# A change to a kernel

A Trainium2 kernel in Tile. Each change is traced through the code before it is run; then its result is given, and at the end why.

## The inputs

From the reference program:

~~~python
D_MODEL = 1024
BATCH = 1
SEQ = 1024
DEPTH = 2
HEAD_DIM = 64
N_RWKV_HEADS = 8
D_RWKV = N_RWKV_HEADS * HEAD_DIM
N_DIFF_HEADS = 4
D_DIFF = N_DIFF_HEADS * 2 * HEAD_DIM
DECAY_LORA = 64
AAA_LORA = 64
GATE_LORA = 128
RWKV_COLS = 3 * D_RWKV + DECAY_LORA + AAA_LORA + GATE_LORA
AB_COLS = RWKV_COLS + 3 * D_DIFF
RWKV_GN_EPS = 64e-5
ROPE_THETA = 500000.0
ROPE_DIM = HEAD_DIM // 4
Q_BLOCK = 128
CHUNK = 128
GMLP_GROUPS = 8
D_GMLP = D_MODEL
D_FF = 2816
CONV_W = 3
N_AB = (DEPTH + 1) // 2
N_C = DEPTH // 2
DEEPNORM_ALPHA = (2 * DEPTH) ** 0.25
DEEPNORM_BETA = (8 * DEPTH) ** -0.25
kernel_name = 'hybrid_rwkv7_diffattn_gmlp_convffn'
~~~

The reference program's inputs, by name, type and shape:

~~~text
x: float32 [1, 1024, 1024]
ab_w_in: float32 [1, 1024, 3328]
ab_shift_mu: float32 [1, 1792]
ab_w0: float32 [1, 512]
ab_w2: float32 [1, 64, 512]
ab_a0: float32 [1, 512]
ab_a2: float32 [1, 64, 512]
ab_g2: float32 [1, 128, 512]
ab_k_k: float32 [1, 512]
ab_k_a: float32 [1, 512]
ab_r_k: float32 [1, 8, 64]
ab_lnx_g: float32 [1, 512]
ab_lnx_b: float32 [1, 512]
ab_lam_q1: float32 [1, 64]
ab_lam_k1: float32 [1, 64]
ab_lam_q2: float32 [1, 64]
ab_lam_k2: float32 [1, 64]
ab_subln_g: float32 [1, 128]
ab_w_out: float32 [1, 1024, 1024]
c_w_in: float32 [1, 1024, 2048]
c_b_in: float32 [1, 2048]
c_ln_g: float32 [1, 1024]
c_ln_b: float32 [1, 1024]
c_w_s: float32 [1, 8, 128, 128]
c_b_s: float32 [1, 8, 128]
c_w_out: float32 [1, 1024, 1024]
ln1_g: float32 [2, 1024]
ln1_b: float32 [2, 1024]
ffn_w_up: float32 [2, 1024, 5632]
ffn_conv_w: float32 [2, 3, 2816]
ffn_conv_b: float32 [2, 2816]
ffn_w_down: float32 [2, 2816, 1024]
ln2_g: float32 [2, 1024]
ln2_b: float32 [2, 1024]
~~~

## The kernel

This version passes the check below. Parts that the changes do not touch are left out, as marked.

~~~python
import math
from contextlib import ExitStack, nullcontext
from itertools import chain, islice
import numpy as np
import concourse.bass as bass
import concourse.tile as tile
from concourse import mybir
PD = [2, 4, 6]
NSTD = int("3")
ROLL = (NSTD + 1) // 2
SQP = [1, 4]
CH = [2, 2, 2, 2, 2, 1]
CHL = int("3")
LP = [0, 3, 4]
PA = [999, 999, 999]
NE = int("5")
LNA = [0, 1, 2, 3, 4, 5, 6, 7]
LNV = [3, 5, 7]
AQ = [0]
AQC = [5]
WLO = "".split(",")
IDV = [9]
WLD = "-,A22,-,-,-,S1+S2".split(",")
DL = int("5")
MN = int("0")
LE = int("1")
FP = int("1")
HA = int("0")
LOV = "T1,T4"
LOG = "T1,T2,B22"
GRES = int("4")
# ... lines 32 to 34 left out
AF = mybir.ActivationFunctionType
ALU = mybir.AluOpType
PSUM = bass.MemoryType.PSUM
DRAM = bass.MemoryType.DRAM
P = 128
D = 1024
S = 1024
KT = D // P
HW = 512
NH = S // HW
FF = 2816
NFT = FF // P
NBANK = dict(zip(("pj", "sc", "at", "ch"), [2, 2, 2, 2]))
ALPHA = 4 ** 0.25
class Ring:
    def __init__(self, tiles):
        self.tiles, self.i = list(tiles), -1
    def __call__(self):
        self.i = (self.i + 1) % len(self.tiles)
        return self.tiles[self.i]
def cut(ts):
    return [t[:, i:i + HW] for t in ts for i in range(0, S, HW)]
class Builder:
    def __init__(self, tc, ctx, a):
# ... lines 59 to 62 left out
        self.const = ent(tc.tile_pool(name="const", bufs=1))
        self.wp = ent(tc.tile_pool(name="wp", bufs=2))
        self.xp = ent(tc.tile_pool(name="xp", bufs=1))
        self.dram = ent(tc.tile_pool(name="dram", bufs=1, space=DRAM))
        c = self.const
        ones = c.tile([P, 1], F32, name="onesD")
        nc.gpsimd.memset(ones, 1.0 / D)
        self.onesD = ones.broadcast_to([P, P])
        self.ident = c.tile([P, P], F32, name="ident")
        self.mhalf = c.tile([P, 8], F32, name="mhalf")
# ... lines 73 to 76 left out
    def xtile(self, i, dt=F32R):
        return self.xp.tile([P, HW], dt, tag=f"x{i}", bufs=2 * KT, name=self.uid("x"))
    def xtiles(self, i):
        return [(self.xtile(i), self.xtile(i)) for k in range(KT)]
    def xhl(self, xa, h):
        return xa[0] if h == 0 else [None] * 4 + xa[1][4:]
    def rsqrt(self, t):
        m = self.mhalf
        if len(t.shape) == 3:
            m = m.rearrange("p (a b) -> p a b", a=t.shape[1])
        else:
            m = m[:, :t.shape[1]]
        self.nc.gpsimd.tensor_tensor(out=t, in0=t, in1=m, op=ALU.pow)
    def turn(self, tag, n):
        self.turns[tag] = (self.turns.get(tag, -1) + 1) % n
        return f"{tag}{self.turns[tag]}"
    def again(self, src, tag, bufs=1, n=None, size=HW):
        return [src.tile([P, size], F32, tag=tag, bufs=bufs, name=self.uid(tag)) for i in range(n or bufs)]
    def gs_some(self):
        return cut([self.again(self.rw, t, size=S)[0] for t in ("LT00", "LT10", "MB0", "BK1")])
    def uid(self, s):
        self.n += 1
        return f"{s}{self.n}"
    def cload(self, name, shape, src=None, pool=None):
        t = (pool or self.const).tile(shape, F32, name=f"c_{name}")
        self.nc.sync.dma_start(t, self.a[name] if src is None else src)
        return t
    def split(self, src, hi, lo, eng=None):
        nc = self.nc
        nc.scalar.copy(hi, src)
        (eng or nc.gpsimd).tensor_tensor(out=lo, in0=src, in1=hi.bitcast(F32), op=ALU.subtract)
    def load_w(self, src, n=1024, extra=False):
        wp = self.wp
        raw = wp.tile([P, 1024], F32, tag="wraw", bufs=2, name=self.uid("wraw"))
# ... lines 111 to 116 left out
        else:
            hi, lo = [wp.tile([P, 1024], F32R, tag=t, bufs=3, name=self.uid(t)) for t in ("whi", "wlo")]
        self.split(raw[:, :n], hi[:, :n], lo[:, :n], self.weng)
        return hi, lo
    def mm3(self, ps, w, x, first, last, **kw):
        mm = self.nc.tensor.matmul
        (wh, wl), (xh, xl) = w, x
        mm(ps, wl, xh, start=first, stop=False, **kw)
        mm(ps, wh, xl, start=False, stop=False, **kw)
        self.last = mm(ps, wh, xh, start=False, stop=last, **kw).ins
    def gemm(self, *args):
        for _ in self.gemm_it(*args):
            pass
    def gemm_it(self, ps, w, xs, n, ks=None, first=True, last=True):
        ks = ks or range(n)
        for i, k in enumerate(ks):
            self.mm3(ps, (w[0][:, k * P:(k + 1) * P], w[1][:, k * P:(k + 1) * P]), xs[k], first and i == 0,
                     last and i == len(ks) - 1)
            yield
    class LN:
        pass
    def ln_new(self, c=slice(0, HW)):
        s = Builder.LN()
        s.eng, s.banks, s.side = self.nc.vector, None, None
        s.s1 = self.s1[:, c]
        s.n, s.c, s.w = 0, c, c.stop - c.start
        return s
    def ln_acc(self, s, z):
        if s.n == 0:
            s.z0 = z
        elif s.n == 1:
            s.eng.tensor_tensor(out=s.s1, in0=s.z0, in1=z, op=ALU.add)
        else:
            s.eng.tensor_tensor(out=s.s1, in0=s.s1, in1=z, op=ALU.add)
        s.n += 1
    def ln_finish(self, s, z, g, b, xhl=None, out=None):
        self.ln_apply(s, z, self.ln_stats(s, z), g, b, xhl, out)
    def ln_stats(self, s, z):
# ... lines 155 to 179 left out
        rt = self.const.tile([P, 4], F32, tag="rt", bufs=2, name=self.uid("lnrt"))[:, :nt]
# ... lines 181 to 213 left out
    def ffn(self, layer, xa, xd, lng, lnb, out=None, xout=None):
        nc, a, rw = self.nc, self.a, self.rw
        vec, act, pool, sync = nc.vector, nc.scalar, nc.gpsimd, nc.sync
        wup, wdq = a["w_up"][layer], a["w_dq"][layer]
        cw = self.const.tile([P, NFT, 4], F32, tag="cw", name=f"cw{layer}")
        sync.dma_start(cw, a["conv"][layer])
        gd = [self.dram.tile([P, S], F32, name=f"gd{layer}_{f}") for f in range(NFT)]
# ... lines 221 to 230 left out
        def operand(src, tiles, eng=None):
            hl = [tiles.pop(0) for _ in range(2)]
            self.split(src, *hl, eng)
            return hl
        sums = Ring([z[0][k] for k in (2, 6, 3, 7)])
        W = {f: {} for f in range(NFT)}
# ... lines 237 to 253 left out
        def gated(f, G):
            c = conv()
            vec.tensor_scalar(out=c, in0=G[:, 0:HW], scalar1=cw[:, f, 0:1], scalar2=cw[:, f, 3:4], op0=ALU.mult, op1=ALU.add)
            for j in (1, 2):
                vec.scalar_tensor_tensor(out=c, in0=G[:, j:j + HW], scalar=cw[:, f, j:j + 1], in1=c, op0=ALU.mult, op1=ALU.add)
            act.activation(c, c, AF.Silu)
            return c
        def store(f, h, c, v, eng=vec):
            eng.tensor_tensor(out=c, in0=c, in1=v, op=ALU.mult)
            sync.dma_start(gd[f][:, h * HW:(h + 1) * HW], c)
        norms = dict(zip(PA, (self.ln_mean, self.ln_var, self.ln_rs)))
        order = [0, None]
        def after(h=0):
            if h:
                return nullcontext()
            order[1] = norms.get(order[0], order[1])
            order[0] += 1
            return self.tc.issue_after(order[1]) if order[1] else nullcontext()
        def std(f, h):
            for _ in load_up(f, ("A11", "A12", "A21", "A22")):
                pass
            G = self.gate()
            for i, names in enumerate((("A11", "A12"), ("A21", "A22"))):
# ... lines 277 to 281 left out
                if i == 0:
                    act.copy(G[:, 2:], ps)
                    if h == 0:
                        pool.memset(G[:, 0:2], 0.0)
                        tails[f] = self.const.tile([P, 2], F32, tag="tail", bufs=NSTD, name=self.uid("tail"))
# ... lines 287 to 295 left out
        X = {"B11": xa[0][:4], "B21": xa[0][4:], "B22": xa[1][4:], "T1": [], "T2": [], "T3": [], "T4": []}
        def second(n, k, tiles):
            z11, z21, z12, z22 = z[0][k], z[0][k + 4], z[1][k], z[1][k + 4]
            o, x, y = {"T1": (z11, z12, z11), "T2": (z11, z22, z11), "T3": (z22, z22, z12), "T4": (z21, z21, z11)}[n]
            vec.tensor_tensor(out=o, in0=x, in1=y, op=ALU.subtract)
            X[n].append(operand(o, tiles, vec if n in LOV else pool))
# ... lines 302 to 304 left out
        def again(*tags):
            ts = f32r(sum([new(t) if t[0] in "LM" else self.again(rw, t) for t in tags], []))
            brief.extend(ts)
            return ts
# ... lines 309 to 314 left out
            def b12(k):
                self.split(z[1][k], *xa[1][k], vec if k in LNV else pool)
# ... lines 317 to 326 left out
        def prod(bank, f, n, x, first=False, after=nullcontext):
            while n not in W[f]:
                next(build)
            w = W[f].pop(n)
            for k in range(4):
                with after():
                    self.mm3(bank, [u[:, k * P:(k + 1) * P] for u in w], X[x][k], first and k == 0, k == 3, skip_group_check=True)
            wt.extend(w)
            if len(wt) > 1:
                next(build, None)
# ... lines 337 to 345 left out
        for i, f in enumerate(early):
# ... lines 347 to 351 left out
            ge[f] = self.dram.tile([P, HW], F32, name=f"ge{layer}_{f}")
# ... lines 353 to 395 left out
        NP = NFT // 2
# ... lines 397 to 402 left out
        G = {i: {} for i in range(NP)}
# ... lines 404 to 422 left out
        WQ = {(ci, q): {} for ci in range(len(chunks)) for q in range(4)}
# ... lines 424 to 432 left out
            def op(names, src, b):
                t = wt if len(wt) > 1 else gt
                hl = [t.pop(0) for _ in range(2)]
                self.split(src, *[v(u, b) for u in hl], vec if names[0] in WLD[ci] else pool)
                for i, n in enumerate(names):
                    WQ[ci, q][n] = hl, [[u[:, (j * b + i) * P:(j * b + i + 1) * P] for u in hl] for j in range(m)]
# ... lines 439 to 468 left out
        def acc(i, j, q, bank, first=False, c=slice(0, HW), ci=None):
            y = z[j][q + 4 * i][:, c]
            if j and ci in AQC and i in AQ:
                t = spare()
                act.copy(t, bank)
                pool.tensor_tensor(out=y, in0=y, in1=t, op=ALU.add)
            elif first:
                vec.scalar_tensor_tensor(out=y, in0=y, scalar=ALPHA, in1=bank, op0=ALU.mult, op1=ALU.add)
            else:
                vec.tensor_tensor(out=y, in0=y, in1=bank, op=ALU.add)
# ... lines 479 to 498 left out
        def p7():
            t = w7.pop(0)
            w4.append(t)
            oc, oq, A_ = t
            pd(A_, oc, oq, "S3", "T3", free=True)
            acc(1, 1, oq, A_, ci=oc)
        def p4():
            oc, oq, A_ = w4.pop(0)
            pd(A_, oc, oq, "A22", "T4", free=True)
            acc(1, 0, oq, A_, oc == 0)
        def p2():
            b, end = hold[q], ci == len(chunks) - 1
            pd(b, ci, q, "A12", "B21", ci == 0, True, end)
            if end:
                acc(0, 0, q, b)
        def p6():
            pd(A, ci, q, "S2", "T2")
            acc(0, 1, q, A, ci == 0, ci=ci)
            w7.append((ci, q, A))
        for ci, q in [(ci, q) for ci in range(len(chunks)) for q in range(4)]:
            if (ci, q) == (DL, 0):
                ra = Ring([rc(), rc(), ra(), ra()])
            A = ra()
# ... lines 522 to 551 left out
        def norm(h, c, s, zc):
            if out is None:
                xn.append(self.xtiles(h))
            fin.append((s, zc, self.ln_stats(s, zc), lng, lnb, xn[h] if xn else None, [o[:, c] for o in (xout or out)[h]]))
        def ln_new(c=slice(0, HW)):
            s = self.ln_new(c)
            if out is not None:
                s.eng = pool
                s.side = self.xtile(0, F32)[:, c]
            return s
# ... lines 562 to 595 left out
    def gmlp(self, xa, xd, lng, lnb, xout):
        nc, a = self.nc, self.a
        xn = []
        NT = HW // P
# ... lines 600 to 605 left out
        bu = gp.tile([P, KT], F32, name="bu")
        nc.sync.dma_start(bu, a["c_bu"])
        gb = gp.tile([P, 2, KT], F32, name="gb")
# ... lines 609 to 613 left out
        bd = gp.tile([P, KT], F32, name="bd")
# ... lines 615 to 625 left out
        for h in range(NH):
            vs = self.gs_some()
            v = [vs[2 * t:2 * t + 2] for t in range(NT)]
            st = [gp.tile([P, 2, 6], F32, tag="st", bufs=4, name=self.uid("st")) for t in range(NT)]
# ... lines 630 to 643 left out
            for t in range(NT):
                mv = gp.tile([P, 2], F32, tag="mv", bufs=2, name=self.uid("mv"))
                nc.vector.bn_aggr(out=mv, in_=st[t])
                rs = gp.tile([P, 1], F32, tag="rsv", bufs=2, name=self.uid("rsv"))
# ... lines 648 to 675 left out
    def out_proj(self, *args):
        for _ in self.out_proj_it(*args):
            pass
        return args[4]
    def out_proj_it(self, wo, ys, xd, z, s, parts=(range(KT),)):
        nc, vec = self.nc, self.nc.vector
        for i, ks in enumerate(parts):
            few = len(ks) < 3 and [self.load_w(wo[:, :, k * P:(k + 1) * P].rearrange("d p c -> p d c")) for k in ks]
            for d in range(KT):
                if i == 0:
                    nc.sync.dma_start(z[d], xd[d])
                w, pd = few or self.load_w(wo[d]), self.up()
                for j, k in enumerate(ks):
                    wk, c = (w[j], d) if few else (w, k)
                    self.mm3(pd, [u[:, c * P:(c + 1) * P] for u in wk], ys[k], j == 0, j == len(ks) - 1)
                    yield
                if i == 0:
                    vec.scalar_tensor_tensor(out=z[d], in0=z[d], scalar=ALPHA, in1=pd, op0=ALU.mult, op1=ALU.add)
                else:
                    vec.tensor_tensor(out=z[d], in0=z[d], in1=pd, op=ALU.add)
                if i == len(parts) - 1:
                    self.ln_acc(s, z[d])
C = 64
NC = HW // C
CDEC = math.exp(-0.5)
VF=[int(x) for x in "0,0,0,0".split(",")]
EN = "11010111,00001111,11111111,01111111,00010001,00000000,00000000".split(",")
TURNS = {"LT0": 3, "LT1": 3, "MB": 3, "BK": 2, "Z": 2, "Y": 2}
class Rwkv:
    def __init__(self, B, pool, ps):
        self.B, self.nc, self.pool, self.ps = B, B.nc, pool, ps
        nc = B.nc
        self.dq = nc.sync
        self.ident = B.ident
        self.last = pool.tile([P, 14], F32, name="lastc")
        nc.gpsimd.memset(self.last, 0.0)
        self.st = [pool.tile([P, C], F32, name=f"st{p}") for p in range(4)]
        for t in self.st:
            nc.gpsimd.memset(t, 0.0)
    def consts(self):
        B, pool = self.B, self.pool
        nc, a = B.nc, B.a
        self.mu = B.cload("mu", [P, 14], pool=pool)
        self.vec = B.cload("rvec", [P, 4, 7], pool=pool)
        for i in (0, 1, 3):
            nc.gpsimd.tensor_scalar(out=self.vec[:, :, i], in0=self.vec[:, :, i], scalar1=0.5, scalar2=None, op0=ALU.mult)
        self.mask = B.cload("cmask", [P, 3, C], pool=pool)
        self.rst = B.cload("rst", [P, P], a["rst"].broadcast_to([P, P]), pool=pool)
        self.bones = B.cload("bones", [P, P], pool=pool)
        self.low = B.cload("low", [P, 32], pool=pool)
    def t(self, tag, bufs=1, shape=(P, HW), dt=F32):
        if tag in TURNS:
            tag, bufs = self.B.turn(tag, TURNS[tag]), 1
        return self.pool.tile(list(shape), dt, tag=tag, bufs=bufs, name=self.B.uid(tag))
    def project(self, f, xa, w=None):
        nc, B = self.nc, self.B
        ps = self.ps.tile([P, HW], F32, tag="pj", bufs=NBANK["pj"], name=B.uid("pj"))
        yield from B.gemm_it(ps, w or B.load_w(B.a["w_rwkv"][f]), xa, KT)
        pr = self.t("pr", 2, (P, HW + 2))[:, 1:]
        nc.scalar.copy(pr[:, 1:], ps)
        nc.gpsimd.tensor_copy(pr[:, 0:1], self.last[:, f:f + 1])
        nc.gpsimd.tensor_copy(self.last[:, f:f + 1], pr[:, HW:])
        return pr
    def shift(self, f, pr, out, eng=None):
        nc = self.nc
        (eng or nc.gpsimd).tensor_tensor(out=out, in0=pr[:, :HW], in1=pr[:, 1:], op=ALU.subtract)
        nc.vector.scalar_tensor_tensor(out=out, in0=out, scalar=self.mu[:, f:f + 1], in1=pr[:, 1:], op0=ALU.mult, op1=ALU.add)
# ... lines 743 to 755 left out
    def lowrank(self, i, lw, xl, rows, tag="pj"):
        B = self.B
        ps = self.ps.tile([P, HW], F32, tag=tag, bufs=NBANK[tag], name=B.uid("pl"))
        B.nc.tensor.matmul(ps, lw[rows], xl[i][rows], start=True, stop=True)
        return ps
    def unit(self, h, p, xs, out):
# ... lines 762 to 764 left out
        O = [slice(0, 64), slice(64, 128)]
        T = [O[1], O[0]]
# ... lines 767 to 781 left out
        lw = self.t("lw", 2, (P, P))
        nc.sync.dma_start(lw, B.a["w_lora"][p][:, 0])
        sg = self.t("sg", 1)
        act.activation(sg, self.lowrank(0, lw, xl, O[0]), AF.Tanh, bias=w0, scale=0.5)
        dve.tensor_scalar(out=sg, in0=sg, scalar1=0.5, scalar2=0.5, op0=ALU.mult, op1=ALU.add)
        aa = self.t("aa", 1)
        act.activation(aa, self.lowrank(0, lw, xl, O[1]), AF.Tanh, bias=a0, scale=0.5)
# ... lines 789 to 791 left out
        alt.tensor_tensor(out=sg, in0=cs, in1=sg, op=ALU.subtract)
        e1, e2 = self.t("e1", 1), self.t("e2", 1)
        act.activation(e1, cs, AF.Exp, scale=-CDEC)
        act.activation(e2, cs, AF.Exp, scale=CDEC)
        act.activation(sg, sg, AF.Exp, scale=-CDEC)
        eL = self.t("eL", 2, (P, NC))
        pool.tensor_copy(eL, e1.rearrange("p (c t) -> p c t", t=C)[:, :, C - 1])
        yield True
        sq = cs
        act.activation(sq, k, AF.Square, scale=k_k)
        ns = self.ps.tile([P, 4, 2], F32, tag="pj", bufs=NBANK["pj"], name=B.uid("ns"))
        for i in range(4):
            nc.tensor.matmul(ns[:, i], sq[:, i * P:(i + 1) * P], self.bones[:, 0:P:C], start=True, stop=True)
        yield
        rn = self.t("rn", 2, (P, 4, 2))
        dve.tensor_scalar(out=rn, in0=ns, scalar1=1e-24, scalar2=4.0, op0=ALU.max, op1=ALU.mult)
        B.rsqrt(rn)
        KB = self.t("KB", 1, (P, NC, P))
        t = KB.rearrange("p c t -> p (c t)")[:, :HW]
        dve.tensor_copy(t.rearrange("p (i e d) -> p i e d", e=2, d=C), rn[:, :, :, None].broadcast_to([P, 4, 2, C]))
        nr = self.ps.tile([P, HW], F32, tag="pj", bufs=NBANK["pj"], name=B.uid("nr"))
        for i in range(4):
            nc.tensor.matmul(nr[:, i * P:(i + 1) * P], t[:, i * P:(i + 1) * P], self.ident, start=True, stop=True)
        kn = cs
        dve.scalar_tensor_tensor(out=kn, in0=k, scalar=k_k, in1=nr, op0=ALU.mult, op1=ALU.mult)
        dve.tensor_scalar(out=t, in0=aa, scalar1=1.0, scalar2=k_a, op0=ALU.subtract, op1=ALU.mult)
        dve.scalar_tensor_tensor(out=k, in0=t, scalar=1.0, in1=k, op0=ALU.add, op1=ALU.mult)
        dve.scalar_tensor_tensor(out=aa, in0=aa, scalar=1.0, in1=kn, op0=ALU.add, op1=ALU.mult)
        yield
        c3 = lambda x: x.rearrange("p (c t) -> p c t", t=C)
        LT = [self.t(f"LT{e}", 2, (P, NC, P)) for e in range(2)]
        for e in range(2):
            o = O[e]
            ca, cr = slice(64 * e, 64 * e + 64), slice(64 - 64 * e, 128 - 64 * e)
            dve.scalar_tensor_tensor(out=LT[e][o, :, ca], in0=c3(kn)[o], scalar=-2.0, in1=c3(sg)[o], op0=ALU.mult, op1=ALU.mult)
            alt2.tensor_tensor(out=LT[e][o, :, cr], in0=c3(r)[o], in1=c3(e1)[o], op=ALU.mult)
            dve.tensor_tensor(out=KB[o, :, ca], in0=c3(aa)[o], in1=c3(e2)[o], op=ALU.mult)
            dve.tensor_tensor(out=KB[o, :, cr], in0=c3(k)[o], in1=c3(e2)[o], op=ALU.mult)
        MB = self.t("MB", 2, (P, NC, P))
        for e in range(2):
            yield
            for c0 in range(0, NC, 4):
                pm = self.ps.tile([P, 4, P], F32, tag="pj", bufs=NBANK["pj"], name=B.uid("pm"))
                for i in range(4):
                    nc.tensor.matmul(pm[:, i], KB[O[e], c0 + i], LT[e][O[e], c0 + i], start=True, stop=True)
                m = self.mask[:, e:e + 2].rearrange("p a t -> p (a t)")[:, None, :].broadcast_to([P, 4, P])
                dve.tensor_tensor(out=MB[O[e], c0:c0 + 4], in0=pm[O[e]], in1=m[O[e]], op=ALU.mult)
                dve.tensor_tensor(out=LT[e][T[e], c0:c0 + 4], in0=pm[T[e]], in1=m[T[e]], op=ALU.mult)
        yield True
        dve.scalar_tensor_tensor(out=kn, in0=r, scalar=r_k, in1=k, op0=ALU.mult, op1=ALU.mult)
        bs = self.ps.tile([P, HW], F32, tag="pj", bufs=NBANK["pj"], name=B.uid("bs"))
        nc.tensor.matmul(bs, self.bones, kn, start=True, stop=True)
        bv = self.t("bv", 2)
        dve.tensor_tensor(out=bv, in0=v, in1=bs, op=ALU.mult)
        Z = self.t("Z", 2, (P, 2, NC, C))
        pt = self.ps.tile([P, 4, P], F32, tag="pj", bufs=NBANK["pj"], name=B.uid("vt"))
        for i in range(4):
            nc.tensor.transpose(pt[:, i], v[:, i * P:(i + 1) * P], self.ident)
        for e in range(2):
            for j in range(2):
                o = Z[T[e], e].rearrange("p (i j) v -> p i j v", j=2)[:, :, j]
                act.copy(o, pt[O[j], :, 64 * e:64 * e + 64])
        ke.tensor_tensor(out=KB, in0=KB, in1=eL[:, :, None].broadcast_to([P, NC, P]), op=ALU.mult)
        BK = self.t("BK", 2, (P, NC, P))
        for c0 in range(0, NC, 4):
            pk = self.ps.tile([P, 4, P], F32, tag="pj", bufs=NBANK["pj"], name=B.uid("pk"))
            for i in range(4):
                nc.tensor.transpose(pk[:, i], KB[:, c0 + i], self.ident)
            (dve.tensor_copy if bk is pool else act.copy)(BK[:, c0:c0 + 4], pk)
        yield True
        Q = 16
        d1 = B.dram.tile([2, 4, NC, Q, Q], F32, name=B.uid("d1"))
        d2 = B.dram.tile([2, 4, NC, Q, Q], F32, name=B.uid("d2"))
        for e in range(2):
            for b in range(4):
                rows = slice(64 * e + Q * b, 64 * e + Q * b + Q)
                self.dq.dma_start(d1[e, b].rearrange("c s t -> s c t"), MB[rows, :, rows])
        I = 8 * NC
        N = self.t("N", 1, (P, 32, 32)).rearrange("p a b -> p (a b)")[:, :Q * Q].rearrange("p (s t) -> p s t", t=Q)
        X = self.t("X", 1, (P, 8, Q))
        pool.memset(X, 0.0)
        for g in range(2):
            self.dq.dma_start(N[I * g:I * g + I], d1.rearrange("e b c s t -> (e b c) s t"))
            pool.memset(X[I * g:I * g + I].rearrange("p m t -> p (m t)")[:, g:8 * Q:Q + 2], 1.0)
        D0 = self.t("D0", 1, (P, NC, 32))
        pool.memset(D0, 0.0)
        for j in range(Q - 1):
            w, n = Q - 1 - j, j // 2 + 1
            t = self.t("sub", 1, (P, 40))[:, :n * w].rearrange("p (m t) -> p m t", t=w)
            dve.tensor_tensor(out=t, in0=X[:, 0:n, j:j + 1].broadcast_to([P, n, w]),
                              in1=N[:, j:j + 1, j + 1:].broadcast_to([P, n, w]), op=ALU.mult)
            self.sub = dve.tensor_tensor(out=X[:, 0:n, j + 1:], in0=X[:, 0:n, j + 1:], in1=t, op=ALU.add)
        for g in range(2):
            self.dq.dma_start(d2.rearrange("e b c (m g) t -> g (e b c) m t", g=2)[g], X[I * g:I * g + I])
        yield True
        XF = self.t("XT", 1, (P, NC, C))
        DT = self.t("XN", 1, (P, NC, 32))
        T1 = self.t("T1", 1, (P, NC, 32))
        p1 = self.ps.tile([P, 2, NC, 32], F32, tag="ch", bufs=NBANK["ch"], name=B.uid("p1"))
        H = [(slice(64 * e, 64 * e + 32), slice(64 * e + 32, 64 * e + 64)) for e in range(2)]
        R4 = [slice(i, i + 32) for i in range(0, P, 32)]
        for e in range(2):
            pool.memset(XF[H[e][0], :, 32:64], 0.0)
            for b in range(4):
                self.dq.dma_start(D0[64 * e + Q * b:64 * e + Q * b + Q, :, b % 2 * Q:b % 2 * Q + Q],
                                  d2[e, b].rearrange("c s t -> s c t"))
        dve.transpose(out=DT.rearrange("p c t -> p (c t)"), in_=D0.rearrange("p c t -> p (c t)"))
        for i, o in enumerate(R4):
            for c in range(NC):
                B.last = nc.tensor.matmul(p1[o, 0, c], MB[o, c, 32 * i:32 * i + 32], DT[o, c], start=True, stop=True,
                                          tile_position=(32 * i, 32 * i)).ins
        yield
        dve.tensor_tensor(out=T1, in0=p1[:, 0], in1=self.low[:, None, :].broadcast_to([P, NC, 32]), op=ALU.mult)
        for i, o in enumerate(R4):
            for c in range(NC):
                B.last = nc.tensor.matmul(p1[o, 1, c], D0[o, c], T1[o, c], start=True, stop=True, tile_position=(32 * i, 32 * i)).ins
        for lo, hi in H:
            dve.tensor_tensor(out=XF[lo, :, 0:32], in0=p1[lo, 1], in1=DT[lo], op=ALU.add)
        p0, p1 = p1, self.ps.tile([P, 2, NC, 32], F32, tag="ch", bufs=NBANK["ch"], name=B.uid("p1"))
        for i, o in ((1, R4[1]), (3, R4[3])):
            for c in range(NC):
                B.last = nc.tensor.matmul(p1[o, 1, c], T1[o, c], D0[o, c], start=True, stop=True, tile_position=(32 * i, 32 * i)).ins
        for lo, hi in H:
            dve.tensor_tensor(out=XF[hi, :, 32:64], in0=p0[hi, 1], in1=DT[hi], op=ALU.add)
            dve.tensor_tensor(out=D0[hi], in0=p1[hi, 1], in1=D0[hi], op=ALU.add)
        for e, (lo, hi) in enumerate(H):
            for c in range(NC):
                B.last = nc.tensor.matmul(p1[hi, 0, c], MB[lo, c, 64 * e + 32:64 * e + 64], XF[lo, c, 0:32], start=True, stop=True,
                                          tile_position=(64 * e, 64 * e + 32)).ins
        yield
        for lo, hi in H:
            act.copy(T1[hi], p1[hi, 0])
        for e, (lo, hi) in enumerate(H):
            for c in range(NC):
                B.last = nc.tensor.matmul(p1[hi, 1, c], D0[hi, c], T1[hi, c], start=True, stop=True,
                                          tile_position=(64 * e + 32, 64 * e + 32)).ins
        yield
        for lo, hi in H:
            act.copy(XF[hi, :, 0:32], p1[hi, 1])
        for x, cols in ((BK, lambda e: slice(64 * e, 64 * e + 64)), (MB, lambda e: slice(64 - 64 * e, 128 - 64 * e))):
            pf = self.ps.tile([P, NC, C], F32, tag="ch", bufs=NBANK["ch"], name=B.uid("pf"))
            for c in range(NC):
                for e, o in enumerate(O):
                    B.last = nc.tensor.matmul(pf[o, c], XF[o, c], x[o, c, cols(e)], start=True, stop=True).ins
            for e, o in enumerate(O):
                (act.copy if e or VF[0] else dve.tensor_copy)(x[o, :, cols(e)], pf[o])
            yield
        Y = self.t("Y", 1, (P, NC, C))
        dg = self.t("dg", 1, (P, NC, C))
        for o in O:
            pool.tensor_tensor(out=dg[o], in0=self.ident[o, o][:, None, :].broadcast_to([C, NC, C]),
                               in1=eL[o, :, None].broadcast_to([C, NC, C]), op=ALU.mult)
        for e in range(2):
            pool.tensor_copy(Z[O[e], e, 0], self.st[p][O[e]])
        yield True
        for c in range(NC):
            bk = self.ps.tile([P, 4, C], F32, tag="ch", bufs=NBANK["ch"], name=B.uid("ch"))
            ry, s2 = bk[:, 0:2], bk[:, 2]
            def mm(o, l, r, start=False, stop=True):
                B.last = nc.tensor.matmul(o, l, r, start=start, stop=stop, skip_group_check=True).ins
            for e in range(2):
                mm(ry[:, e], LT[e][:, c], Z[:, e, c], start=e == 0, stop=False)
                mm(s2[O[e]], dg[O[e], c], Z[O[e], e, c], stop=False)
            for e in range(2):
                (zcopy if e else act.copy)(Z[O[e], e, c], ry[O[e], e])
            yield
            for e in range(2):
                mm(s2[O[e]], BK[:, c, 64 * e:64 * e + 64], Z[:, e, c])
            for e in range(2):
                (zcopy if e else act.copy)(Z[O[e], e, c + 1] if c + 1 < NC else self.st[p][O[e]], s2[O[e]])
            for e in range(2):
                mm(ry[T[e], e], MB[O[e], c, 64 - 64 * e:128 - 64 * e], Z[O[e], e, c])
            for e in range(2):
                (ycopy if e else act.copy)(Y[T[e], c], ry[T[e], e])
            yield
        yield True
        m = self.t("gm", 1, (P, NC))
        with B.tc.issue_after(self.sub.ins):
            dve.reduce_sum(out=m, in_=Y, axis=mybir.AxisListType.X)
        pool.tensor_scalar(out=m, in0=m, scalar1=1.0 / C, scalar2=None, op0=ALU.mult)
        gng = [pool if h and v else dve for v in VF[1:4]]
        gng[0].tensor_tensor(out=Y, in0=Y, in1=m[:, :, None].broadcast_to([P, NC, C]), op=ALU.subtract)
        y2 = self.t("y2", 1, (P, NC, C))
        act.activation(y2, Y, AF.Square)
        dve.reduce_sum(out=m, in_=y2, axis=mybir.AxisListType.X)
        dve.tensor_scalar(out=m, in0=m, scalar1=1.0 / C, scalar2=64e-5, op0=ALU.mult, op1=ALU.add)
        B.rsqrt(m)
        gng[1].tensor_tensor(out=Y, in0=Y, in1=m[:, :, None].broadcast_to([P, NC, C]), op=ALU.mult)
        tag = "ch" if h and p == 3 else "pj"
        pt = self.ps.tile([P, 4, P], F32, tag=tag, bufs=NBANK[tag], name=B.uid("yt"))
        for i in range(4):
            nc.tensor.transpose(pt[:, i], Y[:, 2 * i:2 * i + 2].rearrange("p c v -> p (c v)"), self.ident)
        yf = self.t("y2", 1)
        for e in range(2):
            for j in range(2):
                o = yf[O[e]].rearrange("p (i j t) -> p i j t", j=2, t=C)[:, :, j]
                act.copy(o, pt[O[j], :, 64 - 64 * e:128 - 64 * e])
        lg = self.t("lw", 2, (P, P))
        nc.sync.dma_start(lg, B.a["w_lora"][p][:, 1])
        pg = self.lowrank(1, lg, xl, slice(0, P), tag)
        dve.tensor_scalar(out=yf, in0=yf, scalar1=lnx_g, scalar2=lnx_b, op0=ALU.mult, op1=ALU.add)
        gng[2].tensor_tensor(out=yf, in0=yf, in1=bv, op=ALU.add)
        dve.tensor_tensor(out=yf, in0=yf, in1=pg, op=ALU.mult)
        out(yf)
class QKV:
    def __init__(self, B, pool, ps):
        self.B, self.pool, self.ps = B, pool, ps
        self.q = B.dram.tile([8, 64, S], F32, name="qd")
        self.k = B.dram.tile([8, 64, S], F32, name="kd")
        self.v = B.dram.tile([S, HW], F32, name="vd")
    def t(self):
        return self.pool.tile([P, S], F32, tag="qe", bufs=3, name=self.B.uid("qe"))[:, :HW]
    def qk(self, i, f, xs):
        B, nc = self.B, self.B.nc
        wt = B.load_w(B.a["w_qk"][4 * i + f])
        sc = (0.125, 1.0)[i]
        for h in range(NH):
            ps = self.ps.tile([P, HW], F32, tag="sc", bufs=NBANK["sc"], name=B.uid("pq"))
            yield from B.gemm_it(ps, wt, xs[h], KT)
            dst = (self.q, self.k)[i][:, :, h * HW:(h + 1) * HW]
            o = self.t()
            nc.scalar.mul(o, ps, sc)
            if f:
                nc.scalar.dma_start(dst[:, 16 * f:16 * f + 16], o)
                continue
            w = self.t()
            for j in range(2):
                nc.scalar.mul(w[64 * j:64 * j + 64], ps[64 - 64 * j:128 - 64 * j], sc)
            for j, x in enumerate((o, w)):
                nc.gpsimd.tensor_tensor(out=x, in0=x, in1=self.rope[h][:, j], op=ALU.mult)
            nc.gpsimd.tensor_tensor(out=o, in0=o, in1=w, op=ALU.add)
            for j in range(2):
                nc.scalar.dma_start(dst[:, 8 * j:8 * j + 8], o[64 * j:64 * j + 64])
    def load_rope(self):
        self.rope = [self.pool.tile([P, 2, HW], F32, tag=self.B.turn("BK", 2), name=self.B.uid("rope")) for h in range(NH)]
        for h in range(NH):
            self.B.nc.sync.dma_start(self.rope[h], self.B.a["rope"][h])
    def vt(self, h, t2, xs):
        B, nc = self.B, self.B.nc
        ps = [self.ps.tile([P, HW], F32, tag="sc", bufs=NBANK["sc"], name=B.uid("pv")) for _ in range(2)]
# ... lines 1032 to 1044 left out
NHD = 4
AE = [0, 0, 0]
RW = int("2")
NSC, NAT = NBANK["sc"], NBANK["at"]
QT = S // P
class Attn:
    def __init__(self, B, pool, ps, q, k, v, out, ident):
# ... lines 1052 to 1054 left out
        t = lambda name, shape, dt=F32: pool.tile(shape, dt, name=name)
# ... lines 1056 to 1062 left out
        lam = w[:, :256].rearrange("p (i d) -> p i d", d=64)
        nc.sync.dma_start(w[:, :256], a["lam"].broadcast_to([P, 256]))
        nc.vector.tensor_tensor(out=lam[:, 0:2], in0=lam[:, 0:2], in1=lam[:, 2:4], op=ALU.mult)
        ls = t("lams", [P, 2])
        nc.vector.reduce_sum(out=ls, in_=lam[:, 0:2], axis=mybir.AxisListType.X)
        nc.scalar.activation(ls, ls, AF.Exp)
        self.nlam = t("nlam", [P, 1])
        nc.vector.tensor_tensor(out=self.nlam, in0=ls[:, 1:2], in1=ls[:, 0:1], op=ALU.subtract)
        nc.vector.tensor_scalar(out=self.nlam, in0=self.nlam, scalar1=-0.2, scalar2=None, op0=ALU.add)
        self.sg = t("subg", [P, 1])
        nc.sync.dma_start(self.sg, a["subln_g"])
        nc.vector.tensor_scalar(out=self.sg, in0=self.sg, scalar1=0.8, scalar2=None, op0=ALU.mult)
        self.operands(0)
    def operands(self, i):
        x = lambda dt=F32R: self.B.xtile(i, dt)
        self.q = [[x() for j in range(2)] for c in range(2)]
        self.kh = [[x() for j in range(2)] for c in range(2)]
        self.kl = [[x() for j in range(2)] for c in range(2)]
        self.v = [x(F32) for j in range(2)]
        self.at = [x(F32) for j in range(2)]
    def t(self):
        return self.pool.tile([P, S], F32, tag="qe", bufs=3, name=self.B.uid("ap"))
    def small(self, tag, n, bufs=2):
        return self.pool.tile([P, n], F32, tag=tag, bufs=bufs, name=self.B.uid(tag))
    def load(self, h):
        B, nc = self.B, self.nc
        for j in range(2):
            nc.sync.dma_start(self.v[j].rearrange("p (t d) -> p t d", d=P),
                              self.vd.rearrange("(j t p) f -> j p t f", p=P, j=2)[j][:, :, h * P:(h + 1) * P])
        for c in range(2):
            for src in (self.kd, self.qd):
                raw = self.t() if h != RW else B.wp.tile([P, S], F32, tag="wraw", bufs=2, name=B.uid("araw"))
                for e in range(2):
                    nc.sync.dma_start(raw[64 * e:64 * e + 64], src[2 * h + c])
                for j in range(2):
                    r = raw[:, j * HW:(j + 1) * HW]
                    if src is self.kd:
                        B.split(r, self.kh[c][j], self.kl[c][j])
                    else:
                        q = self.q[c][j]
                        nc.scalar.copy(q, r)
                        nc.gpsimd.tensor_tensor(out=q[64:], in0=r[64:], in1=q[64:].bitcast(F32), op=ALU.subtract)
    def head(self, h):
        B, nc, ident = self.B, self.nc, self.ident
        if h == 2:
            self.operands(1)
        self.load(h)
        yield
        X = mybir.AxisListType.X
        tail = None
        for qt in range(QT):
            j4 = qt % 4
            if j4 == 0:
                o4, ss, inv = self.small("o4", HW, 1), self.small("ss", 4), self.small("inv", 4)
            n = (qt + 1) * P
            nch = (n + HW - 1) // HW
            l = self.small("l", 2)
            A = [None, None]
            for c in (1, 0):
                p = self.t()
                A[c] = p
                m = 3e38
                for s in range(nch):
                    w = min(HW, n - s * HW)
                    ps = self.ps.tile([P, HW], F32, tag="sc", bufs=NSC, name=B.uid("sc"))
                    q = self.q[c][qt // 4][:, j4 * P:(j4 + 1) * P]
                    for i, k in enumerate((self.kl, self.kh)):
                        nc.tensor.matmul(ps[:, :max(w, 256)], q, k[c][s][:, :max(w, 256)], start=i == 0, stop=i == 1)
                    d = w - P if s == nch - 1 else w
                    for a, b, add in ((0, d, self.zero.broadcast_to([P, d])), (d, w, self.mask)):
                        if a < b:
                            mx = self.small("mx", 1, 4)
                            nc.vector.tensor_tensor_reduce(out=p[:, s * HW + a:s * HW + b], in0=ps[:, a:b], in1=add, scale=-1.0,
                                                           scalar=m, op0=ALU.add, op1=ALU.min, accum_out=mx)
                            m = mx
                nc.scalar.activation(p[:, :n], p[:, :n], AF.Exp, bias=m, scale=-1.0, accum_out=l[:, c:c + 1])
            f = self.small("f", 1)
            nc.vector.reciprocal(out=f, in_=l[:, 1:2])
            nc.vector.tensor_scalar(out=f, in0=f, scalar1=l[:, 0:1], scalar2=self.nlam, op0=ALU.mult, op1=ALU.mult)
            nc.vector.reciprocal(out=inv[:, j4:j4 + 1], in_=l[:, 0:1])
            nc.vector.scalar_tensor_tensor(out=A[0][:, :n], in0=A[1][:, :n], scalar=f, in1=A[0][:, :n], op0=ALU.mult,
                                           op1=ALU.add)
            for s in range(nch):
                w = min(HW, n - s * HW)
                pt = self.ps.tile([P, HW], F32, tag="at", bufs=NAT, name=B.uid("tr"))
                for i in range(w // P):
                    nc.tensor.transpose(pt[:, i * P:(i + 1) * P], A[0][:, s * HW + i * P:s * HW + (i + 1) * P], ident)
                (nc.vector.tensor_copy if AE[0] > (qt * 2 + s) % 3 else nc.scalar.copy)(self.at[(s + qt) % 2][:, :w], pt[:, :w])
            po = self.ps.tile([P, P], F32, tag="at", bufs=NAT, name=B.uid("av"))
            for kt in range(qt + 1):
                nc.tensor.matmul(po, self.at[(kt // 4 + qt) % 2][:, kt % 4 * P:(kt % 4 + 1) * P],
                                 self.v[kt // 4][:, kt % 4 * P:(kt % 4 + 1) * P], start=kt == 0, stop=kt == qt)
            oc = o4[:, j4 * P:(j4 + 1) * P]
            if AE[1] > qt % 2:
                nc.vector.tensor_scalar(out=oc, in0=po, scalar1=inv[:, j4:j4 + 1], scalar2=None, op0=ALU.mult)
            else:
                nc.scalar.mul(oc, po, inv[:, j4:j4 + 1])
            nc.scalar.activation(po, oc, AF.Square, accum_out=ss[:, j4:j4 + 1])
            if j4 == 3:
                nc.vector.tensor_scalar(out=ss, in0=ss, scalar1=1.0 / P, scalar2=1e-5, op0=ALU.mult, op1=ALU.add)
                B.rsqrt(ss)
                for j in range(4):
                    nc.vector.tensor_scalar(out=o4[:, j * P:(j + 1) * P], in0=o4[:, j * P:(j + 1) * P],
                                            scalar1=ss[:, j:j + 1], scalar2=None, op0=ALU.mult)
                pt = self.ps.tile([P, HW], F32, tag="at", bufs=NAT, name=B.uid("ot"))
                for j in range(4):
                    nc.tensor.transpose(pt[:, j * P:(j + 1) * P], o4[:, j * P:(j + 1) * P], ident)
                nc.scalar.mul(o4, pt, self.sg)
                self.out(qt // 4, h, o4)
            yield
CHAIN_PRIO, SUB_PRIO, GN_PRIO, MID_PRIO, DEC_PRIO = 3000, 2500, 2000, 500, 500
NQ = 60, 36, 48, 48, 0, 0, 0, 0, 0
AT = 0, 0, 0, 9, 9, 9, 8, 0
PIN = 1
MIX = 3, 3, 3, 3, 3, 3, 4, 3
LY,RY = 5, 1
FR = 3, 3, 2.5, 3, 3, 3
AO = 0
WE = 0, 0, 0, 0, 1, 1, 1, 1
WM = 1, 0, 0, 0, 1, 1, 1, 1
AT0 = 3
HD = 1
W6,W7,FC = 48, 40, 1
def program(tc, ctx, a, out):
    nc = tc.nc
    B = Builder(tc, ctx, a)
    pool = B.rw = ctx.enter_context(tc.tile_pool(name="rw", bufs=1))
    ps = ctx.enter_context(tc.tile_pool(name="ps", bufs=1, space=PSUM))
    R = Rwkv(B, pool, ps)
    Q = QKV(B, pool, ps)
    yr = B.dram.tile([NH, KT, P, HW], F32, name="yr")
    xs = [None] * NH
    ys = [[None] * KT for h in range(NH)]
    def load_x(h):
        xs[h] = B.xtiles(h)
        for k in range(KT):
            raw = Q.t() if h else R.t(("r", "v", "sg", "aa", "cs", "e1", "e2", "dg")[k])
            nc.sync.dma_start(raw, a["x"][h, k])
            B.split(raw, *xs[h][k], nc.vector if k % 2 or not h else nc.gpsimd)
    def y_out(h, k, t):
        if k == KT - 1 or (h, k) == (1, 3):
            ys[h][k] = (B.xtile(h), B.xtile(h))
            B.split(t, *ys[h][k])
        else:
            (nc.sync if k < 4 else nc.scalar).dma_start(yr[h, k], t)
    def load_y(h, ks):
        for k in ks:
            ys[h][k] = (B.xtile(h), B.xtile(h))
            raw = Q.t() if RY else B.wp.tile([P, S], F32, tag="wraw", bufs=2, name=B.uid("yraw"))[:, :HW]
            nc.sync.dma_start(raw, yr[h, k])
            B.split(raw, *ys[h][k], nc.vector if k % 2 else nc.gpsimd)
    again = B.again
    qkv = ([(Q.qk, i, f, xs) for f in range(4) for i in range(2)] + [(Q.vt, h, t, xs) for t in range(2) for h in range(NH)])
    units = [R.unit(h, p, xs, lambda t, h=h, p=p: y_out(h, p, t)) for h in range(NH) for p in range(4)]
    def stage(u, prio=0):
        with tc.high_priority(prio):
            while not next(units[u], True):
                pass
    def it_qkv():
        for f, *args in qkv:
            yield from f(*args)
    def it_front(u):
        B.weng = (nc.vector, nc.gpsimd)[WE[u]]
        if u == 4:
            yield from R.half(xs[1])
        for end in units[u]:
            if end:
                break
            yield
    def it_mid(u):
        stage(u, DEC_PRIO)
        yield
        end = False
        while not end:
            with tc.high_priority(MID_PRIO):
                end = next(units[u])
            yield
    def mix(it, slow, n):
        k = 0
        next(slow)
        for _ in it:
            k += 1
            if k % n == 0:
                next(slow, None)
            yield
        for _ in slow:
            pass
    def pull(it, n):
        for _ in range(n):
            next(it, None)
    def weave(u, it, n, na=0):
        last, done, j = None, 0, 0
        while True:
            with tc.issue_after(last) if last and PIN > 1 else nullcontext(), tc.high_priority(CHAIN_PRIO):
                if next(units[u], True):
                    return
            last = B.last
            want = int(n[0] + j * n[1])
            with tc.issue_after(last) if PIN else nullcontext():
                pull(it, want - done)
            last, done, j = B.last, max(done, want), j + 1
            for _ in range((j * na + AO) // 16 - ((j - 1) * na + AO) // 16):
                next(attn)
    B.weng = nc.vector
    w = [B.load_w(a["w_rwkv"][12])]
    load_x(0)
    B.weng = nc.gpsimd
    w.append(B.load_w(a["w_rwkv"][13]))
    it = R.half(xs[0], w)
    pull(it, HD)
    nc.sync.dma_start(B.ident, a["ident"])
    R.consts()
    pull(it, 1000)
    ln = [[B.cload(f"{n}{s}", [P, KT], a[n][s]) for s in range(4)] for n in ("ln_g", "ln_b")]
    for _ in it_front(0):
        pass
    Q.load_rope()
    load_x(1)
    fq = it_qkv()
    pull(mix(chain(it_front(1), islice(fq, NQ[0])), it_mid(0), MIX[0]), 1000)
    stage(0, MID_PRIO)
    pull(mix(chain(it_front(2), islice(fq, NQ[1])), it_mid(1), MIX[1]), 1000)
    stage(0, SUB_PRIO)
    stage(0, SUB_PRIO)
    for i in range(8):
        if i < 7:
            if i > 0:
                stage(i - 1, GN_PRIO)
            stage(i + 1, MID_PRIO)
            stage(i + 1, SUB_PRIO)
        if i == AT0:
            pull(fq, 1000)
            A = Attn(B, pool, ps, Q.q, Q.k, Q.v, lambda j, hd, t: y_out(j, 4 + hd, t), R.ident)
            attn = (x for hd in range(4) for x in A.head(hd))
            next(attn)
        B.weng = (nc.vector, nc.gpsimd)[WM[i]]
        if i == LY:
            load_y(0, range(6))
        if i < 6:
            fill = chain(it_front(i + 3) if i < 5 else (), islice(fq, NQ[i + 2]))
            total = (24 + 16 * (i == 1)) * (i < 5) + NQ[i + 2]
            fill = mix(fill, it_mid(i + 2), MIX[i + 2])
        elif i == 6:
            B.up = lambda: ps.tile([P, HW], F32, tag="pj", bufs=NBANK["pj"], name=B.uid("wo"))
            B.acc = [[again(pool, t)[0] for t in ("r", "v", "sg", "aa", "cs", "e1", "e2")] + again(pool, "k", 2, 1)]
            B.s1, = again(pool, "k", 2, 1)
            B.s2 = again(pool, "lx0") + again(pool, "lx1", 2, 1)
            B.gate = Ring(again(pool, "pr", 2, size=HW + 2))
            st = [B.ln_new() for h in range(NH)]
            fill = fill0 = B.out_proj_it(a["w_out"], ys[0], a["x"][0], B.acc[0], st[0], (range(6), (6, 7)))
            total = W6
        else:
            stage(6, GN_PRIO)
            load_y(0, (6,))
            load_y(1, (0, 1, 2, 4, 5, 6))
            B.acc.append(cut([again(pool, t, size=S)[0] for t in ("LT02", "LT12", "MB2", "BK0")]))
            fill1 = B.out_proj_it(a["w_out"], ys[1], a["x"][1], B.acc[1], st[1], ((0, 1, 2, 4, 5, 6), (3, 7)))
            fill = chain(fill0, fill1)
            total = W7
        weave(i, fill, (FC, max(total / 16, FR[i] if i < 6 else 0)), AT[i])
        if i < 6:
            pull(fill, 1000)
        if i < 7:
            weave(i + 1, iter(()), (0, 0))
    stage(7, GN_PRIO)
    pull(fill0, 1000)
    banks = [again(ps, t, NBANK[t]) for t in ("ch", "at", "sc", "pj")]
    banks = sum(banks, [])
    B.ln = Ring(banks[:2])
    B.up = Ring(banks[2:])
    B.sq = Ring(again(pool, "bv", 2))
    xa = []
    xd = [B.dram.tile([NH, KT, P, HW], F32, name=f"xd{i}") for i in range(3)]
    xd = [[[t[h, d] for d in range(KT)] for h in range(NH)] for t in xd]
    def norm(h, s):
        xa.append(B.xtiles(h))
        B.ln_finish(s, B.acc[h], ln[0][0], ln[1][0], B.xhl(xa, h), xd[0][h])
    norm(0, st[0])
    pull(fill1, 1000)
    norm(1, st[1])
    B.conv = Ring(again(pool, "lx1", 2, 1))
    xa = B.ffn(0, xa, xd[0], ln[0][1], ln[1][1], xout=xd[1])
    xa = B.gmlp(xa, xd[1], ln[0][2], ln[1][2], xd[2])
    B.ffn(1, xa, xd[2], ln[0][3], ln[1][3], out=[[out[h, d] for d in range(KT)] for h in range(NH)])
f32 = np.float32
SEQ, DM, FFD, RWKV_COLS = 1024, 1024, 2816, 1792
def w_tiles(w):
    k, f = w.shape
    return np.ascontiguousarray(w.reshape(k // 128, 128, f // 128, 128).transpose(2, 1, 0, 3)).reshape(f // 128, 128, k)
def w_rows(w):
    k, f = w.shape
    return np.ascontiguousarray(w.reshape(k // 256, 2, 128, f // 512, 512).transpose(3, 0, 2, 1, 4)).reshape(
        f // 512, k // 256, 128, 1024)
def cols(v):
    return np.ascontiguousarray(v.reshape(-1, 128).T)
def layout(i):
    a = {}
    a["x"] = np.ascontiguousarray(i["x"][0].T.reshape(8, 128, 2, 512).transpose(2, 0, 1, 3))
    w = i["ab_w_in"][0]
    a["w_rwkv"] = w_tiles(w[:, :RWKV_COLS])
    d = np.arange(512).reshape(8, 64)
    perm = np.concatenate([d[:, 0:8].ravel(), d[:, 8:16].ravel()] + [d[:, 16 * f:16 * f + 16].ravel() for f in (1, 2, 3)])
    qk = w[:, RWKV_COLS:RWKV_COLS + 1024]
    a["w_qk"] = np.concatenate([w_tiles(qk[:, :512][:, perm]), w_tiles(qk[:, 512:][:, perm])])
    a["w_v"] = w_rows(w[:, RWKV_COLS + 1024:])[0]
    a["mu"] = cols(i["ab_shift_mu"][0])
    a["rvec"] = np.ascontiguousarray(np.stack(
        [cols(i[n][0].reshape(-1)) for n in ("ab_w0", "ab_a0", "ab_k_k", "ab_k_a", "ab_r_k", "ab_lnx_g", "ab_lnx_b")], 2))
    lo = np.stack([np.concatenate([i["ab_w2"][0], i["ab_a2"][0]]).reshape(128, 4, 128), i["ab_g2"][0].reshape(128, 4, 128)], 2)
    a["w_lora"] = np.ascontiguousarray(lo.transpose(1, 0, 2, 3))
    a["lam"] = np.concatenate([i[n][0] for n in ("ab_lam_q1", "ab_lam_q2", "ab_lam_k1", "ab_lam_k2")])[None]
    a["subln_g"] = np.ascontiguousarray(i["ab_subln_g"][0][:, None])
    a["w_out"] = w_tiles(i["ab_w_out"][0])
    wi = i["c_w_in"][0]
    a["c_wu"] = w_tiles(wi[:, :DM])
    a["c_wv"] = w_rows(wi[:, DM:])
    a["c_wo"] = w_tiles(i["c_w_out"][0])
    a["c_bu"] = cols(i["c_b_in"][0, :DM])
    a["c_bv"] = np.ascontiguousarray(i["c_b_in"][:, DM:])
    a["c_ln"] = np.ascontiguousarray(np.stack([cols(i["c_ln_g"][0]), cols(i["c_ln_b"][0])], 1))
    a["c_ws"] = np.ascontiguousarray(i["c_w_s"][0].transpose(2, 0, 1))
    a["c_bs"] = i["c_b_s"][0].reshape(1, -1)
    a["w_up"] = np.stack([w_tiles(i["ffn_w_up"][j]) for j in range(2)])
    w = np.roll(i["ffn_w_down"].reshape(2, 11, 2, 128, 2, 4, 128), -ROLL, 1)
    w = np.stack([w[:, :, 0, :, 0], w[:, :, 1, :, 0], w[:, :, 1, :, 1], w[:, :, 0, :, 1]], 3)
    a["w_dq"] = np.ascontiguousarray(w.transpose(0, 1, 4, 2, 3, 5)).reshape(2, 11, 4, 128, 512)
    a["conv"] = np.ascontiguousarray(np.concatenate([i["ffn_conv_w"], i["ffn_conv_b"][:, None]], 1).reshape(
        2, 4, 22, 128).transpose(0, 3, 2, 1))
    for n in ("g", "b"):
        a["ln_" + n] = np.stack([cols(i[f"ln{k}_{n}"][j]) for j in range(2) for k in (1, 2)])
    s, t = np.arange(128) % 64, np.arange(64)
    strict, incl = (s[:, None] < t).astype(f32), (s[:, None] <= t).astype(f32)
    a["cmask"] = np.stack([strict, incl, strict], 1)
    a["rst"] = (np.arange(128) % 64 != 0).astype(f32)[None]
    a["low"] = (s[:, None] % 32 >= 16) & (np.arange(32) < 16)
    a["bones"] = np.kron(np.eye(2), np.ones((64, 64))).astype(f32)
    a["ident"] = np.eye(128, dtype=f32)
    a["tril"] = np.tril(np.ones((128, 128), f32))
    a["tri"] = np.triu(np.ones((128, 128), f32))
    inv = f32(500000.0) ** (-np.arange(0, 16, 2, dtype=f32) / f32(16))
    ang = np.arange(SEQ, dtype=f32)[None] * inv[:, None]
    c, sn = np.cos(ang).astype(f32), np.sin(ang).astype(f32)
    tab = np.stack([np.tile(c, (16, 1)), np.concatenate([np.tile(-sn, (8, 1)), np.tile(sn, (8, 1))])])
    a["rope"] = np.ascontiguousarray(tab.reshape(2, 128, 2, 512).transpose(2, 1, 0, 3))
    return {k: np.ascontiguousarray(v, dtype=f32) for k, v in a.items()}
def kernel(**inputs):
    import concourse.bacc as bacc
    from concourse.bass_utils import run_bass_kernel_spmd
    a = layout({k: np.asarray(v) for k, v in inputs.items()})
    nc = bacc.Bacc("TRN2", target_bir_lowering=False, num_devices=1, dynamic_dma_scratch_size=1024)
    aps, arrays = {}, {}
    for k, v in a.items():
        arrays[f"in_{k}_dram"] = v
        aps[k] = nc.dram_tensor(f"in_{k}_dram", v.shape, mybir.dt.from_np(v.dtype), kind="ExternalInput").ap()
    out = nc.dram_tensor("out_0_dram", (NH, KT, P, HW), F32, kind="ExternalOutput").ap()
    with tile.TileContext(nc, schedule_with_timeline_sim=True) as tc:
        with ExitStack() as ctx:
            program(tc, ctx, aps, out)
    r = run_bass_kernel_spmd(nc, [arrays], core_ids=[0])
    y = np.asarray(r.results[0]["out_0_dram"])
    return np.ascontiguousarray(y.transpose(0, 3, 1, 2)).reshape(1, S, D)
~~~

## The check

Each version is built for the chip and then run in the instruction-level simulator with its race detector on. The run must end, and the outputs must be finite and agree with the reference within bounds. A version can fail by a data race, a semaphore race, a deadlock, NaN or inf, wrong values, a read of memory that it has not written, or a refusal by the build. The simulator fills memory that was never written with NaN and refuses most reads of bytes that still belong to an earlier tile. Tile gives a tile its slot at its first write; tiles of one tag take their slots in the order in which the code first writes them, while other ready work may be reordered; a deadlock over slots is found when the kernel is built.

## Change 1, to the kernel above

~~~diff
--- before.py
+++ after.py
@@ -905,6 +905,7 @@
         for i, o in enumerate(R4):
             for c in range(NC):
                 B.last = nc.tensor.matmul(p1[o, 1, c], D0[o, c], T1[o, c], start=True, stop=True, tile_position=(32 * i, 32 * i)).ins
+        yield
         for lo, hi in H:
             dve.tensor_tensor(out=XF[lo, :, 0:32], in0=p1[lo, 1], in1=DT[lo], op=ALU.add)
         p0, p1 = p1, self.ps.tile([P, 2, NC, 32], F32, tag="ch", bufs=NBANK["ch"], name=B.uid("p1"))
@@ -1176,13 +1177,14 @@
 PIN = 1
 MIX = 3, 3, 3, 3, 3, 3, 4, 3
 LY,RY = 5, 1
-FR = 3, 3, 2.5, 3, 3, 3
+FR = 3, 3, 1, 1, 3, 3
 AO = 0
 WE = 0, 0, 0, 0, 1, 1, 1, 1
 WM = 1, 0, 0, 0, 1, 1, 1, 1
 AT0 = 3
 HD = 1
-W6,W7,FC = 48, 40, 1
+W6, W7, FC = 48, 40, 1
+MF = 8, 12, 8, 8, 0, 0, 8, 0
 def program(tc, ctx, a, out):
     nc = tc.nc
     B = Builder(tc, ctx, a)
@@ -1319,11 +1321,11 @@
             fill1 = B.out_proj_it(a["w_out"], ys[1], a["x"][1], B.acc[1], st[1], ((0, 1, 2, 4, 5, 6), (3, 7)))
             fill = chain(fill0, fill1)
             total = W7
-        weave(i, fill, (FC, max(total / 16, FR[i] if i < 6 else 0)), AT[i])
+        weave(i, fill, (FC, max((total - MF[i]) / 16, FR[i] if i < 6 else 0)), AT[i])
+        if i < 7:
+            weave(i + 1, fill, (MF[i] / 6, MF[i] / 6))
         if i < 6:
             pull(fill, 1000)
-        if i < 7:
-            weave(i + 1, iter(()), (0, 0))
     stage(7, GN_PRIO)
     pull(fill0, 1000)
     banks = [again(ps, t, NBANK[t]) for t in ("ch", "at", "sc", "pj")]
~~~

### Trace

1. The hunks in order.
 - A bare `yield` goes into `Rwkv.unit`, between the `p1[o, 1, c]` matmuls and the `XF[lo, :, 0:32]` adds. Live there, among others: `D0`, `T1`, `DT`, `XF`, one `ch` bank.
 - `FR[2]` goes 2.5 to 1 and `FR[3]` goes 3 to 1. `MF` is a new 8-entry tuple.
 - The first `weave` gets `(total - MF[i]) / 16`. The inverse stage of unit i+1 is now woven with `fill`, where it had an empty iterator, and `pull(fill, 1000)` moves behind it.

2. Yields in the inverse stage: after the `MB`/`DT` matmuls, the new one, after `p1[hi, 0]`, after `p1[hi, 1]`, and two in the `pf` loop. That is six, then `yield True`. So `weave(i + 1, ...)` pulls at j=0..5 with `want = int(MF/6*(j+1))`: for MF=8 it is 1, 2, 4, 5, 6, about 8; for MF=12 it ends at 12. The stage boundaries marked True do not move, so each `stage` call still runs the same part.

3. Does the new suspension lose state? `p1` is a generator local. The rebinding `p0, p1 = p1, ...` comes after the yield, and the XF adds still read the old `p1[lo, 1]`. Inverse and chain take tag `ch`; the fill takes `pj` or `sc`. Both `ch` slots belong to the inverse there, and nothing in the printed fill asks for one.

4. Slot cycles: can a fill tile need a slot whose holder is read later by the inverse? After the yields the inverse reads, among others, `MB`, `BK`, `D0`, `eL` and `st`, and writes `Z`.
 - `eL` has two slots. Unit i+2 writes its `eL` in the DEC stage at the fill's first `next(slow)`, taking the slot of unit i, whose `dg` product was written earlier.
 - `MB` and `LT` turn over three tags: unit i+2 takes the tag of i-1, whose chain ended an iteration before.
 - `BK` and `Z` are first written in the MID stage, outside the fill. `KB` of i+1 has its last read there too, before either weave.
 - `XT`, `XN`, `T1`, `Y` are asked for only by the inverse in the printed lines, and `dg` besides only by `load_x(0)`, before the weaves. `half` is left out.
 No forward edge is formed.

5. `issue_after(last)` on PE: `last = B.last` is read right after the inverse step, and each of the six steps issues a matmul that sets it. Fill matmuls go behind an inverse matmul, and no inverse matmul reads a fill result. With `PIN = 1` the unit's own steps get no reverse edge. Acyclic.

6. Fill amounts. i=0: (72-8)/16=4. i=1: (88-12)/16=4.75. i=2: 24-8=16, rate 1, so the first weave reaches int(1+15)=16 and the second about 24. i=3 is the same. `pull(fill, 1000)` finishes front(i+3) and mid(i+2) before the next iteration calls `stage(i + 1, MID_PRIO)` on unit i+2. i=5: the mix drains at its first pull.

7. Attention against slower fronts: `operands(1)` takes all sixteen `x1` slots from `xs[1]`, so front(7) must have been coded before head 2. One initial pull, nine at i=3 and nine at i=4 make 19; a head has nine yields, so head 2 starts at the last step of weave 4. `FR[4]` is still 3 and `MF[4]` is 0, so 25 pulls are reached at j=8. Fronts 5 and 6 end in iterations 2 and 3. `operands(0)` follows front(3), coded at i=0, and `pull(fq, 1000)`.

8. i=6: does the fill reach `ys[0][6]` while it is None? `load_y(0, (6,))` comes at i=7, and part 0 has 8*6=48 yields. First weave: 40/16=2.5, int(1+37.5)=38. Second: at most 8. The sum is 46, below 49, so part 1 is not entered.

9. The same fill beside unit 7's inverse: `B.acc[0]` takes `r v sg aa cs e1 e2 k`. Their printed last reads by unit 7 are in MID (`kn`, `r`, `k`, `v`), coded before weave 6. The inverse uses `dg`, which is not in that list. `ln_acc` belongs to part 1 and has not run.

10. PSUM with different row tiles: new `p1[hi, 1]` uses (32,32) and (96,96), then `p1[hi, 0]` uses (0,32) and (64,96). The yield is before both groups, so no fill is coded between them; per quadrant eight matmuls of the other quadrant still lie between. The Trainium skill's PSUM page says MATMULs start and complete in program order, but warns that row tiles may not share a bank at one time, so a small doubt remains. Fill writes other banks.

11. Edges left over: `MF[7]` is read once, with 0; with `na=0` the second weave draws no attention step; no tile is added. Of the left-out parts, `half` could bear on tags and cannot be checked. The riskiest new access is the out-projection beside unit 7's inverse, closed by `(total - MF[i]) / 16`, which holds it to 46 steps. The forecast is a pass.

Verdict before the run: it passes the check (chance of passing: 90 in 100).

### Result

The version passed the check. It also gave the right result on a Trainium2 chip.

## Why change 1 passed

A near version deadlocked:

~~~text
DeadlockException: Deadlock detected!
Tile cw1_15494 (needed by I-15495, InstDMACopy from kernel.py::219) is waiting for a slot of tag 'cw' of pool 'const' (bufs=1); all of that tag's slots are held by cw0_8761.
Tile x1022_5714 (needed by I-5718, InstDMACopy from kernel.py::1091) is waiting for a slot of tag 'x1' of pool 'xp' (bufs=16); all of that tag's slots are held by x55_362, x56_363, x57_364, x58_365, x59_366, x60_367, x61_368, x62_369, x63_370, x64_371, x65_372, x66_373, x67_374, x68_375, x69_376, x70_377.
[cut]
~~~

From that version to this one:

~~~diff
--- before.py
+++ after.py
@@ -1178,5 +1178,5 @@
 MIX = 3, 3, 3, 3, 3, 3, 4, 3
 LY,RY = 5, 1
-FR = 3, 3, 1, 1, 1, 0
+FR = 3, 3, 1, 1, 3, 3
 AO = 0
 WE = 0, 0, 0, 0, 1, 1, 1, 1
@@ -1185,5 +1185,5 @@
 HD = 1
 W6, W7, FC = 48, 40, 1
-MF = 12, 12, 8, 8, 8, 0, 8, 0
+MF = 8, 12, 8, 8, 0, 0, 8, 0
 def program(tc, ctx, a, out):
     nc = tc.nc
~~~

The tightest place is head 2 of attention. Its `operands(1)` asks for sixteen `x1` tiles, and `bufs=2 * KT` gives exactly sixteen slots, all held by `xs[1]`. `it_front(7)` reads `xs[1]` and is coded as fill at i=4.

Attention advances 1+9+9=19 times by the end of the first weave at i=4. A head yields nine times, so call 19 starts head 2, right after the fill pull at j=15. In this version `FR[4]` is 3, so the front's 24 projection steps are pulled by j=8, where `want` is 25.

The near version had `FR[4]` 1 and `MF[4]` 8: max(16/16, 1)=1, so only 16 pulls came before head 2. The rest of front 7 was coded after tiles that need its input's slots. The message shows this: `x1022_5714` waits on `x55_362` to `x70_377`, for a DMA of attention's `load`. The `cw1` wait is likely downstream of it.

The rule comes from the code and the message: tiles of one tag take slots in coded order, and a slot frees only after its old tile's last access, read or write. The changes to `MF[0]` and `FR[5]` do not bear on it.

The trace in hindsight. The forecast was right. Step 7 decided it: it counted 19 attention calls, placed head 2 "at the last step of weave 4", and set that against "25 pulls are reached at j=8". That is exactly the order the near version broke.

Step 11 names "the out-projection beside unit 7's inverse" as the riskiest access. Its count of 38+8=46 against 48 holds, but the place that a run broke is step 7's. Steps 4 and 9 rested partly on left-out lines, `half` among them, and the build closes that slot doubt. The row-tile doubt of step 10 is answered for this version by the right result on the chip.

To carry over. When fill is moved from one weave to a later one, count the pulls made before each point that asks for a full tag's slots, and check that every reader of the old tiles is coded by then.
